# A change to a kernel

A Trainium2 kernel in raw Bass. Each change is traced through the code before it is run; then its result is given, and at the end why.

## The inputs

From the reference program:

~~~python
D_MODEL = 1024
BATCH = 1
SEQ = 512
DEPTH = 2
N_EVEN = (DEPTH + 1) // 2
N_ODD = DEPTH // 2
F32 = jnp.float32
NORM_EPS = 1e-6
D_FF = 2816
CONV_WIDTH = 4
LRU_WIDTH = D_MODEL // 2
LRU_BLOCKS = 8
LRU_BLOCK = LRU_WIDTH // LRU_BLOCKS
LRU_C = 8.0
RWKV_WIDTH = D_MODEL // 2
RWKV_HEADS = 8
RWKV_HEAD_DIM = RWKV_WIDTH // RWKV_HEADS
DECAY_RANK = 64
ICLR_RANK = 64
GATE_RANK = 128
RWKV_GN_EPS = 64e-5
SHIFT_WIDTH = 3 * RWKV_WIDTH + DECAY_RANK + ICLR_RANK + GATE_RANK
AB_IN = 2 * LRU_WIDTH + SHIFT_WIDTH
AB_MIX = LRU_WIDTH + RWKV_WIDTH
DN_HEADS = 8
DN_HEAD_DIM = 128
DN_WIDTH = DN_HEADS * DN_HEAD_DIM
DN_CHUNK = 64
C_IN = 4 * DN_WIDTH + 2 * DN_HEADS
kernel_name = 'hybrid_rglru_rwkv7_gdn_macaron'
~~~

The reference program's inputs, by name, type and shape:

~~~text
x: float32 [1, 512, 1024]
ffn_norm: float32 [2, 2, 1024]
ffn_w_gate: float32 [2, 2, 1024, 2816]
ffn_w_up: float32 [2, 2, 1024, 2816]
ffn_w_down: float32 [2, 2, 2816, 1024]
mix_norm: float32 [2, 1024]
final_norm: float32 [1024]
ab_w_in: float32 [1, 1024, 2816]
lru_conv_w: float32 [1, 4, 512]
lru_conv_b: float32 [1, 512]
lru_gate_a_w: float32 [1, 8, 64, 64]
lru_gate_a_b: float32 [1, 512]
lru_gate_x_w: float32 [1, 8, 64, 64]
lru_gate_x_b: float32 [1, 512]
lru_a_param: float32 [1, 512]
rwkv_mu: float32 [1, 1792]
rwkv_w0: float32 [1, 512]
rwkv_w2: float32 [1, 64, 512]
rwkv_a0: float32 [1, 512]
rwkv_a2: float32 [1, 64, 512]
rwkv_g2: float32 [1, 128, 512]
rwkv_k_k: float32 [1, 512]
rwkv_k_a: float32 [1, 512]
rwkv_r_k: float32 [1, 8, 64]
rwkv_ln_w: float32 [1, 512]
rwkv_ln_b: float32 [1, 512]
ab_w_out: float32 [1, 1024, 1024]
c_w_in: float32 [1, 1024, 4112]
dn_conv_w: float32 [1, 4, 3072]
dn_A_log: float32 [1, 8]
dn_dt_bias: float32 [1, 8]
dn_norm: float32 [1, 128]
c_w_out: float32 [1, 1024, 1024]
~~~

## The kernel

This version passes the check below. Parts that the changes do not touch are left out, as marked.

~~~python
from contextlib import ExitStack, contextmanager
import concourse.bass as bass
import numpy as np
from concourse import mybir
ALU = mybir.AluOpType
ACT = mybir.ActivationFunctionType
F32 = mybir.dt.float32
F32R = mybir.dt.float32r
P = 128
SEQ = 512
D_MODEL = 1024
D_FF = 2816
KB = D_MODEL // P
FB = D_FF // P
HALF_FB = FB // 2
# ... lines 16 to 18 left out
C_ORDER = [b + h for p in range(4) for b in (8, 0, 16) for h in (2 * p, 2 * p + 1)] + list(range(24, 32))
CHUNK = 64
NCHUNK = SEQ // CHUNK
TT = SEQ // P
HEADS = 8
RING = 4
SPLIT = 2
UNIT = HALF_FB * P
EPS = 1e-6
# ... lines 28 to 39 left out
NPARAM = sum(n for _, n in PARAMS.values())
# ... lines 41 to 55 left out
        self.eng, self.sem, self.base, self.n = eng, sem, 0, 0
# ... lines 57 to 66 left out
        self.name, self.sem, self.base = name, sem, base
    def __call__(self, n):
        return self.sem, self.base + n
def layout(inputs):
    v = {k: np.asarray(a) for k, a in inputs.items()}
    def cols(a):
        return a.reshape(-1, P).transpose(1, 0)
    def blocks(w):
# ... lines 75 to 91 left out
    down = np.stack([blocks(w) for w in v["ffn_w_down"].reshape(4, D_FF, D_MODEL)])
# ... lines 93 to 106 left out
def hybrid_trunk_kernel(nc, x, params, const, w_gate, w_up, w_down, ab_in, ab_out, lru_a, lru_x,
                        rwkv_wa, rwkv_g, c_in, c_tail, c_out, out, plan=("ffn0", "ab", "ffn1", "ffn2", "c", "ffn3")):
    units, base = [], {}
    for phase in plan:
        base[phase] = len(units)
# ... lines 112 to 121 left out
    n_units = len(units)
    norm_of = {phase: n for n, phase in enumerate(plan)}
    n_norms = len(plan) + 1
    norm_cols = []
    for phase in plan:
# ... lines 127 to 132 left out
    with ExitStack() as ctx:
# ... lines 134 to 141 left out
        X_AT = 0
        H_AT = X_AT + KB * SEQ
        ACT_AT = H_AT + 2 * KB * SEQ
        RAW_AT = ACT_AT + 2 * FB * SEQ
        WS_AT = RAW_AT + RING * UNIT
        TMP_AT = WS_AT + 2 * SPLIT * UNIT
        RSTD_AT = TMP_AT + 4 * SEQ
        ACC_AT = RSTD_AT + SEQ
        CONST_AT = ACC_AT + SEQ
        PARAM_AT = CONST_AT + NCONST
        X = at("X", X_AT, [P, KB, SEQ])
        H = at("H", H_AT, [P, 2, KB, SEQ], F32R)
        H_PARTS = (H[:, 0], H[:, 1])
        HF = at("HF", H_AT, [P, KB, SEQ])
        A = at("A", ACT_AT, [P, 2, FB, SEQ], F32R)
        RAW = at("RAW", RAW_AT, [P, RING, UNIT])
        WS = at("WS", WS_AT, [P, 2, SPLIT, UNIT], F32R)
        GS = at("GS", TMP_AT, [P, 2, SEQ])
        US = at("US", TMP_AT + 2 * SEQ, [P, 2, SEQ])
        RSTD = at("RSTD", RSTD_AT, [P, SEQ])
        ACC = at("ACC", ACC_AT, [P, SEQ])
        CST = at("CST", CONST_AT, [P, NCONST])
        PRM = at("PRM", PARAM_AT, [P, NPARAM])
        def con(name):
            i = CONSTS.index(name) * P
            return CST[:, i:i + P]
# ... lines 168 to 173 left out
        PS = ctx.enter_context(nc.psum_tensor("banks", [P, 8, SEQ], F32))
        BANK = [PS[:, i, :] for i in range(8)]
        GATE, UP, DOWN, SQ = BANK[0:2], BANK[2:4], BANK[4:6], BANK[6]
# ... lines 177 to 182 left out
        lo_ready = sem("weights_lo_ready")
        unit_done = sem("unit_done")
# ... lines 185 to 188 left out
        x_ready, sq_ready, acc_ready = pair_of("x_ready"), pair_of("sq_ready"), pair_of("acc_ready")
        hw_ready, hhi_ready, h_ready = pair_of("hw_ready"), pair_of("hhi_ready"), pair_of("h_ready")
        sum_ready, rms_ready, rstd_ready = sem("sum_ready"), sem("rms_ready"), sem("rstd_ready")
        acc_clear = sem("acc_clear")
        out_ready, stored = sem("out_ready"), sem("stored")
# ... lines 194 to 226 left out
        INV = [{k: at(f"{k}{b}", RAW_AT + (5 * b + n) * SEQ, [P, NCHUNK, CHUNK]) for n, k in enumerate(("TT", "TM", "XX", "XT", "IU"))}
               for b in range(2)]
        TKM = [at(f"TKM{b}", TMP_AT + b * SEQ, [P, NCHUNK, CHUNK]) for b in range(2)]
        MKM = [at(f"MKM{b}", TMP_AT + (2 + b) * SEQ, [P, NCHUNK, CHUNK]) for b in range(2)]
        STAGE = at("STAGE", RAW_AT + 10 * SEQ, [P, 1, SEQ])
        TMPQ = quad("TMPQ", TMP_AT)
        PAD = at("PAD", TMP_AT, [P, 2, 516])
        SPARE_AT = (PARAM_AT + NPARAM + 7) // 8 * 8
        G2 = at("G2", SPARE_AT, [P, SEQ])
        SMALL = at("SMALL", SPARE_AT + SEQ, [P, 16, 4])
# ... lines 237 to 243 stand in the diff
        def ab_bank(t):
            return BANK[t if t < 4 else t % 2]
        def aux_bank(m):
            return BANK[(4, 5, 6, 7, 2, 3)[m % 6]]
        def ab_place(t):
            if t < 6:
                return LOW[:, :] if t == 4 else ACC[:, :]
# ... lines 251 to 253 left out
        before_ab = plan[plan.index("ab") - 1] if "ab" in plan else None
# ... lines 255 to 308 left out
        HALF_BANK = TT * CHUNK
        def two_banks(first, rows=slice(0, P), upper=False):
# ... lines 311 to 319 left out
        def by_head(t, rows=slice(0, P), cols=slice(0, CHUNK)):
# ... lines 321 to 327 left out
        def head_block(first, rows, e, upper=False):
            at_col = HALF_BANK * upper + e % TT * CHUNK
# ... lines 330 to 339 left out
        def odd_sums(n):
            return 4 * n - 1 if n else 0
# ... lines 342 to 396 left out
        def last_use(eng, phase):
            if phase.startswith("ffn"):
                for j in range(2):
                    eng.wait_ge(us_ready[j], (ffn_index[phase] + 1) * (FB // 2))
# ... lines 401 to 403 left out
        def _(sp):
            def load(u, slot, src, cols):
                if fits(u - RING + 1):
                    sp.wait_ge(lo_ready, u - RING + 1)
                sp.dma_start(RAW[:, slot, 0:cols], src).then_inc(w_landed[slot], 16)
            sp.dma_start(PRM[:, :], params).then_inc(x_landed[0], 16)
            load(0, 0, *units[0])
            for i in range(KB // 2):
                sp.dma_start(X[:, 2 * i:2 * i + 2, :], x[:, 2 * i:2 * i + 2, :]).then_inc(x_landed[i], 16)
# ... lines 413 to 415 left out
            sp.dma_start(CST[:, :], const).then_inc(landed, 16)
            for phase in plan:
                u0 = base[phase]
                if phase.startswith("ffn"):
# ... lines 420 to 426 left out
                    u1 = u0 + 2 * FB
                    with sp.Fori(0, KB // 2) as i:
# ... lines 429 to 431 left out
                else:
                    count = AB_BLOCKS if phase == "ab" else C_BLOCKS
                    for j in range(count + KB):
                        if phase == "ab" and j == RING:
                            sp.wait_ge(unit_done, u0)
                            for half in range(2):
                                rows = slice(half * CHUNK, (half + 1) * CHUNK)
                                sp.wait_ge(lw_zero, 1)
                                for k, w in enumerate((lru_a, lru_x)):
                                    sp.dma_start(LW[rows, k, :, rows], w[half]).then_inc(small_weights, 16)
                            sp.dma_start(WA2[:, :], rwkv_wa).then_inc(small_weights, 16)
                            sp.dma_start(G2[:, :], rwkv_g).then_inc(small_weights, 16)
                        if phase == "c" and j == RING:
                            sp.wait_ge(unit_done, u0)
                            sp.dma_start(CT[:, :, :], c_tail).then_inc(c_tail_landed.sem, 16)
                        if phase == "ab" and j == count:
# ... lines 448 to 457 stand in the diff
                s = c % SPLIT
                high, low = weights or (WS[:, 0, s], WS[:, 1, s])
                pe.wait_ge(lo_ready, c + 4 * i + 1)
                for j, r in enumerate(rows):
                    cols = slice((at_col + j) * P, (at_col + j + 1) * P)
                    if norm is not None:
                        pe.wait_ge(h_ready[r % 2], KB // 2 * norm + r // 2 + 1)
                    if ready is not None:
                        ready(r)
                    upper, lower = (part[r] if isinstance(part, list) else part[:, r, :] for part in src)
                    pe.matmul(bank[:, :], high[:, cols], upper, start=first and j == 0, stop=False)
                    pe.matmul(bank[:, :], high[:, cols], lower, start=False, stop=False)
                    mm = pe.matmul(bank[:, :], low[:, cols], upper,
                                   start=False, stop=last and j == len(rows) - 1)
                if done:
                    mm.then_inc(unit_done, 1)
            def first_two(phase, banks):
                c, n = base[phase], norm_of[phase]
                unit(banks[0], c, 0, H_PARTS, range(KB - 1), True, False, norm=n, done=False)
                unit(banks[1], c + 1, 0, H_PARTS, range(2), True, False, norm=n, done=False)
                unit(banks[0], c, 0, H_PARTS, [KB - 1], False, True, norm=n, at_col=KB - 1)
                unit(banks[1], c + 1, 0, H_PARTS, range(2, KB - 2), False, False, at_col=2, done=False)
# ... lines 480 to 490 left out
            def norm_sum(n):
                if n:
                    pe.wait_ge(ones_split, 1)
                    pe.wait_ge(sum_lo, n)
                    pe.wait_ge(rms_ready, n)
                    pe.matmul(SQ[:, :], ONES_R[:, :], SUM_HI[:, :], start=True, stop=False)
                    pe.matmul(SQ[:, :], ONES_R[:, :], SUM_LO[:, :], start=False, stop=True).then_inc(sum_ready, 1)
                    return
                pe.wait_ge(landed, 16)
                pe.wait_ge(acc_ready[0], 4)
                pe.wait_ge(acc_ready[1], 3)
                pe.wait_ge(sq_ready[1], 4)
                pe.matmul(SQ[:, :], con("ones"), ACC[:, :], start=True, stop=False)
                pe.matmul(SQ[:, :], con("ones"), US[:, 1, :], start=False, stop=True).then_inc(sum_ready, 1)
            def ffn_up(phase, i, j):
                q = ffn_index[phase] * (FB // 2)
# ... lines 507 to 509 left out
                unit(GATE[j], c, i, H_PARTS, range(KB), True, True)
                if fits(q + i):
                    pe.wait_ge(us_ready[j], q + i)
                unit(UP[j], c + 1, i, H_PARTS, range(KB), True, True)
            def ffn_down(phase, i, j, first=False):
                c = base[phase] + 2 * FB + 2 * j
                pe.wait_ge(x_ready[j], KB // 2 * (norm_of[phase] + 1) + i)
                for k in range(2):
                    if first:
                        for b in range(2):
# ... lines 520 to 525 stand in the diff
            four_ways = [(r, crossed(r) if c >= TT else r, c) for k in range(TT) for c in (k, TT + k) for r in (lo_half, hi_half)]
            def tokens_turned(first, src, b, upper, across):
                for r, a, c in four_ways:
                    tr = pe.matmul(head_block(first, a if across else r, c, upper), src[r, b, c * CHUNK:(c + 1) * CHUNK],
                                   con("ident")[r, r], start=True, stop=True)
                tr.then_inc(tr_mm, 1)
            def pe_first_u(q, z):
                w = INV[z]
# ... lines 534 to 572 left out
            def mix_out(phase, ready):
                n, c = norm_of[phase], base[phase] + AB_BLOCKS
                def rows_of(m, rows, wait):
                    more = (MORE_HI[:, m - 2], MORE_LO[:, m - 2]) if m in (2, 3) else None
                    unit(BANK[4 + m] if m < 4 else DOWN[m % 2], c + m, 0, (MIX_HI, MIX_LO), rows, rows[0] == 0, rows[-1] == KB - 1,
                         ready=ready if wait else None, at_col=rows[0], done=rows[-1] == KB - 1, weights=more)
# ... lines 579 to 587 left out
                for m in range(4, KB):
                    pe.wait_ge(x_ready[m % 2], KB // 2 * (n + 1) + (m // 2 if m >= 6 else 1))
                    rows_of(m, range(KB), False)
            for phase in plan:
                if phase.startswith("ffn"):
                    q = ffn_index[phase] * (FB // 2)
                    if q:
                        pe.wait_ge(gs_ready[0], q)
                        pe.wait_ge(us_ready[0], q)
                    if base[phase]:
                        first_two(phase, (GATE[0], UP[0]))
                        ffn_up(phase, 0, 1)
                    else:
                        first_units(phase)
                    with pe.Fori(1, FB // 2) as i:
                        for j in range(2):
# ... lines 604 to 612 stand in the diff
                    def aux_free(m):
                        if m in (4, 5):
                            pe.wait_ge(z_read, m - 1)
                        for name, first, count in ((gate_read, 0, 8), (low_read, 8, 8), (ss_max, 16, 4), (tr_read, 20, 4)):
                            if first <= m - 6 < first + count:
                                pe.wait_ge(name, m - 6 - first + 1)
                    def gates(k):
# ... lines 620 to 623 left out
                    for t in range(2, AB_BLOCKS):
                        if t >= 4:
                            pe.wait_ge(z_read, t - 3 if t < 6 else t - 1)
                        unit(ab_bank(t), u0 + t, 0, H_PARTS, range(KB), True, True)
# ... lines 628 to 761 left out
                    def scan_block(b, rows, upper=False):
                        at_col = HALF_BANK * upper + b // 2 * CHUNK
# ... lines 764 to 806 left out
                    for b in range(4):
                        pe.wait_ge(out_read, b + 1)
                        pe.matmul(BANK[b][:, :], con("ones_half"), YF[:, b, :], start=True, stop=True).then_inc(mean_mm, 1)
# ... lines 810 to 821 left out
                if phase == "c":
                    n, u0 = norm_of[phase], base[phase]
                    dense = iter(range(4 * C_BLOCKS))
                    def slot():
# ... lines 826 to 828 left out
                        unit(c_bank(t), u0 + t, 0, H_PARTS, (2 * k, 2 * k + 1), k == 0, k == 3, norm=n if t == 0 else None,
                             at_col=2 * k, done=k == 3)
# ... lines 831 to 847 left out
                        pe.matmul(BANK[7][:, 192:224], con("ones"), flat_g, start=True, stop=True).then_inc(gcum_mm.sem, 1)
# ... lines 849 to 882 left out
                    blocks = [(r, e, slice(e * CHUNK, (e + 1) * CHUNK)) for e in range(NCHUNK) for r in (lo, hi)]
# ... lines 884 to 893 left out
                    def core(p):
                        K, QQ, V = KQV[p % 2]
                        cols = [slice(j * P, (j + 1) * P) for j in range(TT)]
# ... lines 897 to 1052 left out
                    def mixed_rows(m, rows):
                        if m < 2 and rows[0] == 0:
                            pe.wait_ge(*c_z(C_BLOCKS - 1 + m))
                        if m >= 4:
                            pe.wait_ge(x_ready[m % 2], KB // 2 * (n + 1) + (m // 2 if m >= 6 else 1))
                        more = (MORE_C_HI[:, m - 2], MORE_C_LO[:, m - 2]) if m in (2, 3) else None
                        unit(BANK[(0, 1, 3, 6)[m]] if m < 4 else DOWN[m % 2], u0 + C_BLOCKS + m, 0, (C_HI, C_LO), rows, rows[0] == 0,
                             rows[-1] == KB - 1, ready=head_split if m == 0 else None, at_col=rows[0], done=rows[-1] == KB - 1, weights=more)
                    for m in range(2):
                        mixed_rows(m, range(5))
                    heads_back(3)
                    for m in range(2):
                        mixed_rows(m, (5,))
                    mixed_rows(2, range(6))
                    for m in range(3):
# ... lines 1068 to 1088 stand in the diff
                cols = units[c][1]
                act.wait_ge(w_landed[c % RING], 16 * (c // RING + i + 1))
                if done is not None:
                    act.wait_ge(unit_done, done)
                elif fits(c + 4 * i - SPLIT + 1):
                    act.wait_ge(unit_done, c + 4 * i - SPLIT + 1)
                act.activation(WS[:, 0, c % SPLIT, 0:cols] if dst is None else dst, RAW[:, c % RING, 0:cols], ACT.Copy).then_inc(hi_ready, 1)
            def square(n, i, j):
                if j == 0 and fits(KB // 2 * n + i):
                    act.wait_ge(acc_ready[0], KB // 2 * n + i)
                if j == 1 and fits(odd_sums(n) + i):
                    act.wait_ge(acc_ready[1], odd_sums(n) + i)
                    if n:
                        act.wait_ge(sum_ready, n)
                act.activation(US[:, j, :], X[:, 2 * i + j, :], ACT.Square).then_inc(sq_ready[j], 1)
            def residual(n, i, j):
                act.wait_ge(x_ready[j], KB // 2 * n + i + 1)
                square(n, i, j)
                if n < n_norms - 1:
                    act.wait_ge(hw_ready[j], KB // 2 * n + i + 1)
                    act.activation(H[:, 0, 2 * i + j, :], GS[:, j, :], ACT.Copy).then_inc(hhi_ready[j], 1)
            def sum_split(n):
                act.wait_ge(acc_ready[1], odd_sums(n + 1))
                last_use(act, plan[n - 1])
                act.activation(SUM_HI[:, :], ACC[:, :], ACT.Copy).then_inc(sum_hi, 1)
            def root(n):
                act.wait_ge(sum_ready, n + 1)
                act.activation(RSTD[:, :], SQ[:, :], ACT.Sqrt, bias=EPS, scale=1.0 / D_MODEL).then_inc(rms_ready, 1)
# ... lines 1117 to 1120 left out
            def ffn_hi(phase, i, j):
                q = ffn_index[phase] * (FB // 2) + i
                act.wait_ge(prod_ready[j], q + 1)
                act.activation(A[:, 0, 2 * i + j, :], US[:, j, :], ACT.Copy).then_inc(ahi_ready[j], 1)
# ... lines 1125 to 1158 left out
            for i in range(KB // 2):
                act.wait_ge(x_landed[i], 32 if i == 0 else 16)
                for j in range(2):
                    w = norm_cols[0] + 2 * i + j
                    act.activation(H[:, 0, 2 * i + j, :], X[:, 2 * i + j, :], ACT.Copy,
                                   scale=PRM[:, w:w + 1]).then_inc(hhi_ready[j], 1)
# ... lines 1165 to 1176 left out
            for phase in plan:
                if base[phase]:
                    if norm_of[phase] == 1:
                        act.activation(ONES_R[:, :], con("ones"), ACT.Copy).then_inc(ones_split, 1)
# ... lines 1181 to 1183 left out
                if phase.startswith("ffn"):
# ... lines 1185 to 1193 left out
                    def down(i, j):
                        for k in range(2):
                            split_next(base[phase] + 2 * FB + 2 * j + 2 + k, i)
                        residual(norm_of[phase] + 1, i, j)
# ... lines 1198 to 1204 left out
                    with act.Fori(1, FB // 2 - 1) as i:
                        for j in range(2):
                            up(i, j)
                    i = FB // 2 - 1
# ... lines 1209 to 1214 left out
                    with act.Fori(0, KB // 2 - 1) as i:
                        for j in range(2):
                            down(i, j)
                    if phase == before_ab:
                        ap = PRM[:, PARAMS["lru_a_param"][0]:PARAMS["lru_a_param"][0] + 4]
                        step.link(act.activation(SMALL[:, 0, :], ap, ACT.Abs))
                        act.activation(SMALL[:, 1, :], SMALL[:, 0, :], ACT.Exp, scale=-1.0).then_inc(sp_act, 1)
                        act.wait_ge(sp_vec, 1)
                        act.activation(SMALL[:, 3, :], SMALL[:, 2, :], ACT.Ln).then_inc(sp_act, 1)
# ... lines 1224 to 1230 stand in the diff
                        for b in range(4):
                            act.wait_ge(gate_mm, 4 * k + b + 1)
                            act.activation((RG, IG)[k][:, b, :], aux_bank(4 * k + b)[:, :], ACT.Sigmoid,
                                           bias=par(("lru_gate_a_b", "lru_gate_x_b")[k], b)).then_inc(gate_read, 1)
                    def decays(b):
                        for k in range(2):
                            m = 2 * b + k
                            act.wait_ge(small_mm, m + 1)
                            act.activation((SIG, AL)[k][:, b, :], aux_bank(8 + m)[:, :], ACT.Sigmoid,
                                           bias=par(("rwkv_w0", "rwkv_a0")[k], b)).then_inc(low_read, 1)
                    def conv_start(t):
                        act.wait_ge(z_read, t + 1)
                        act.activation(XC[:, t, :], PAD[:, t % 2, 3:3 + SEQ], ACT.Identity, scale=par("lru_conv_w", 12 + t),
                                       bias=par("lru_conv_b", t)).then_inc(conv_begun, 1)
                    for t in range(1, AB_BLOCKS):
# ... lines 1246 to 1252 left out
                        if 4 <= t < 18:
# ... lines 1254 to 1256 left out
                            act.activation(ab_place(t), PAD[:, t % 2, 3:3 + SEQ], ACT.Copy,
                                           scale=KEEP[:, ab_mix(t):ab_mix(t) + 1]).then_inc(z_kept, 1)
# ... lines 1259 to 1273 left out
                        if t == 8:
                            sigmoids(1)
                            act.wait_ge(p_ready, 2)
                            act.activation(ACC[:, :], ACC[:, :], ACT.Sigmoid).then_inc(low_ready, 1)
                            step.wait()
                            act.activation(CUM[:, :, :], LA[:, :, :], ACT.Square).then_inc(lru_sq, 1)
                        if t == 9:
# ... lines 1281 to 1283 left out
                            act.activation(LU[:, :, :], LU[:, :, :], ACT.Sqrt).then_inc(lru_root, 1)
                        if t == 11:
                            decays(3)
                        if t == 10:
                            act.wait_ge(p_ready, 6)
                            for b in range(4):
                                act.activation(KKSQ[:, b, :], KF[:, b, :], ACT.Square, scale=par("rwkv_k_k", b)).then_inc(kk_sq, 1)
                        if t == 13:
# ... lines 1292 to 1294 left out
                            act.activation(KN[:, :, :], KN[:, :, :], ACT.Exp, scale=-0.5,
                                           bias=float(10 * np.log(2.0))).then_inc(inv_norm_ready, 1)
                        if t == 14:
                            act.wait_ge(cum_ready, 1)
                            act.activation(PINV[:, :, :], CUM[:, :, :], ACT.Exp, scale=DECAY_C).then_inc(exp_ready, 1)
                        if t == 15:
                            act.wait_ge(exp_ready, 1)
                            act.wait_ge(cum_ready, 2)
                            act.activation(CUM[:, :, :], CUM[:, :, :], ACT.Exp, scale=-DECAY_C).then_inc(exp_ready, 1)
                            act.activation(CPRE[:, :, :], CPRE[:, :, :], ACT.Exp, scale=-DECAY_C).then_inc(exp_ready, 1)
                    act.wait_ge(unit_done, u0 + AB_BLOCKS)
# ... lines 1306 to 1315 left out
                    for b in range(4):
                        act.wait_ge(dev_ready, b + 1)
                        act.activation(TMPQ[:, b, :], DF[:, b, :], ACT.Square).then_inc(out_sq_ready, 1)
                    for b in range(4):
                        act.wait_ge(out_sq_mm, b + 1)
                        act.activation(TMPQ[:, b, :], BANK[4 + b][:, :], ACT.Ln, scale=1.0 / CHUNK, bias=64e-5).then_inc(logs_ready, 1)
                    act.wait_ge(logs_ready, 4)
                    act.activation(TMPQ[:, :, :], TMPQ[:, :, :], ACT.Exp, scale=-0.5).then_inc(decay_ready, 1)
# ... lines 1324 to 1326 left out
                if phase == "c":
# ... lines 1328 to 1331 left out
                    def piece():
# ... lines 1333 to 1336 left out
                        if k == 1 and 0 <= t < 24:
# ... lines 1338 to 1341 left out
                            act.activation(c_place(t)[:, :], PAD[:, t % 2, 3:3 + SEQ], ACT.Copy,
                                           scale=par("dn_conv_w", 72 + C_ORDER[t])).then_inc(c_tap.sem, 1)
                        u = t - 1
                        if k == 2 and 0 <= u < C_BLOCKS:
# ... lines 1346 to 1348 left out
                            act.activation(TANH[:, :], c_place(u)[:, :] if u < 24 else c_place(u), ACT.Tanh,
                                           scale=0.5).then_inc(c_tanh.sem, 1)
# ... lines 1351 to 1360 left out
                    def roots(p):
# ... lines 1362 to 1368 left out
                        if p < 4:
                            act.activation(SQK, LNK, ACT.Exp, scale=0.5, bias=float(np.log(0.5))).then_inc(c_sqk.sem, 1)
                        if p:
                            act.activation(RN, RN, ACT.Exp, scale=-0.5).then_inc(c_rn.sem, 1)
                    def heads_back(p):
                        for s in range(2):
                            act.wait_ge(*c_ot_mm(2 * p + s + 1))
                            act.activation(O[:, 2 * p + s, :], banks(s)[2][:, :], ACT.Copy, scale=par("dn_norm")).then_inc(c_o.sem, 1)
# ... lines 1377 to 1410 left out
                    def core(p):
# ... lines 1412 to 1416 left out
                                act.activation(C_TTH[r, TT * s:TT * (s + 1), :], CS[s]["TT"][r, :, r], ACT.Copy).then_inc(c_tth.sem, 1)
# ... lines 1418 to 1445 left out
                        act.activation(by_head(C_U21, hi), two_banks(5, hi, upper=True), ACT.Copy, scale=-1.0).then_inc(c_u21.sem, 1)
# ... lines 1447 to 1488 left out
                    for g in range(32):
                        piece()
                        if g == 18:
                            act.wait_ge(*tail_scaled(2))
                            step.link(act.activation(TL[:, 5], TL[:, 4], ACT.Abs))
                            act.activation(TL[:, 6], TL[:, 5], ACT.Exp, scale=-1.0).then_inc(al_act.sem, 1)
                            al = PARAMS["dn_A_log"][0]
                            act.activation(TL[:, 9, 0, :], PRM[:, al:al + HEADS], ACT.Exp).then_inc(al_act.sem, 1)
# ... lines 1497 to 1514 left out
                    split_hi(u0 + C_BLOCKS + 2, 0, done=u0 + C_BLOCKS, dst=MORE_C_HI[:, 0, :])
                    for g in range(4):
                        piece()
                    split_hi(u0 + C_BLOCKS + 3, 0, done=u0 + C_BLOCKS, dst=MORE_C_HI[:, 1, :])
# ... lines 1519 to 1521 left out
                if phase in ("ab", "c"):
                    c0 = base[phase] + (AB_BLOCKS if phase == "ab" else C_BLOCKS)
                    act.wait_ge(mixer_done[phase], 1)
                    for m in range(KB):
                        if m < 2:
                            split_hi(c0 + m + 4, 0, done=c0 + m + 1)
                        elif m in (4, 5):
                            split_hi(c0 + m + 2, 0)
# ... lines 1530 to 1537 stand in the diff
                pool.wait_ge(sq_ready[j], KB // 2 * n + i + 1)
                if j == 0 and fits(odd_sums(n) + i):
                    pool.wait_ge(acc_ready[1], odd_sums(n) + i)
                if j == 1:
                    pool.wait_ge(acc_ready[0], KB // 2 * n + i + 1)
                pool.tensor_tensor(ACC[:, :], ACC[:, :], US[:, j, :], ALU.add).then_inc(acc_ready[j], 1)
            def clear(n):
                if n:
                    pool.wait_ge(sum_ready, n)
                pool.memset(ACC[:, :], 0.0).then_inc(acc_clear, 1)
                pool.wait_ge(acc_clear, n + 1)
            def squares(n):
# ... lines 1550 to 1552 left out
                with pool.Fori(1, KB // 2 - 1) as i:
# ... lines 1554 to 1556 left out
                if 0 < n < n_norms - 1:
                    pool.wait_ge(h_ready[1], KB // 2 * (n + 1))
                    residual(n, KB // 2 - 1, 1)
            def triangle(q, z):
# ... lines 1561 to 1564 left out
                pool.tensor_tensor(w["TM"][:, :, :], w["TT"][:, :, :], half("ident"), ALU.subtract).then_inc(tm_ready[z], 1)
# ... lines 1566 to 1581 left out
            def stage(q, l):
                if l == 1:
                    pool.wait_ge(hi_ready, base["ab"] + AB_BLOCKS)
                    pool.wait_ge(lo_ready, base["ab"] + AB_BLOCKS)
# ... lines 1586 to 1591 left out
            for phase in plan:
                if phase == "ab":
                    pool.wait_ge(unit_done, base[phase])
# ... lines 1595 to 1616 left out
                if phase == "c":
                    pool.wait_ge(unit_done, base[phase])
                    pool.memset(XTF_C[:, :, :], 0.0).then_inc(c_xtf_zero.sem, 1)
                    for p in range(HEADS // 2):
# ... lines 1621 to 1625 left out
                        pool.tensor_tensor(C_TM[:, :, :], C_TM[:, :, :], half("ident"), ALU.subtract).then_inc(c_tm.sem, 1)
# ... lines 1627 to 1648 left out
        def _(vec):
            def split_more(c, m, high, low):
                vec.wait_ge(hi_ready, c + m + 1)
                vec.tensor_tensor(low[:, m - 2, :], RAW[:, (c + m) % RING, 0:KB * P], high[:, m - 2, :].bitcast(F32),
                                  ALU.subtract).then_inc(lo_ready, 1)
            def split_lo(c, i):
                cols = units[c][1]
                vec.wait_ge(hi_ready, c + 4 * i + 1)
                vec.tensor_tensor(WS[:, 1, c % SPLIT, 0:cols], RAW[:, c % RING, 0:cols],
                                  WS[:, 0, c % SPLIT, 0:cols].bitcast(F32), ALU.subtract).then_inc(lo_ready, 1)
# ... lines 1659 to 1663 left out
            def residual_add(n, i, j, bank, factor, done):
                vec.wait_ge(unit_done, done)
                vec.scalar_tensor_tensor(X[:, 2 * i + j, :], bank[:, :], factor, X[:, 2 * i + j, :],
                                         ALU.mult, ALU.add).then_inc(x_ready[j], 1)
            def residual_split(n, i, j):
                q = KB // 2 * n + i
                vec.wait_ge(x_ready[j], q + 1)
# ... lines 1671 to 1679 left out
            def inverse_root(n):
                vec.wait_ge(rms_ready, n + 1)
                vec.reciprocal(RSTD[:, :], RSTD[:, :]).then_inc(rstd_ready, 1)
            def scaled(phase, i, j, k):
                q = ffn_index[phase] * (FB // 2) + i
                vec.wait_ge(unit_done, base[phase] + 4 * i + 2 * j + k + 1)
# ... lines 1686 to 1689 left out
            def product(phase, i, j):
# ... lines 1691 to 1693 left out
                vec.tensor_tensor(US[:, j, :], GS[:, j, :], US[:, j, :], ALU.mult).then_inc(prod_ready[j], 1)
# ... lines 1695 to 1717 left out
            for i in range(KB // 2):
                for j in range(2):
# ... lines 1720 to 1724 left out
                    vec.sem_inc(x_ready[j], 1)
                if i == 0:
                    split_lo(1, 0)
            def square_added(i, j):
                vec.wait_ge(sq_ready[j], i + 1)
                if j == 0 and i:
                    vec.wait_ge(acc_ready[1], i)
                if j == 1:
                    vec.wait_ge(acc_ready[0], i + 1)
                vec.tensor_tensor(ACC[:, :], ACC[:, :], US[:, j, :], ALU.add).then_inc(acc_ready[j], 1)
# ... lines 1735 to 1741 left out
            for phase in plan:
                if base[phase]:
                    vec.wait_ge(sum_hi, norm_of[phase])
                    vec.tensor_tensor(SUM_LO[:, :], ACC[:, :], SUM_HI[:, :].bitcast(F32), ALU.subtract).then_inc(sum_lo, 1)
                split_lo(base[phase] + 2 if base[phase] else 3, 0)
                inverse_root(norm_of[phase])
                vec.wait_ge(rstd_ready, norm_of[phase] + 1)
                if phase.startswith("ffn"):
# ... lines 1750 to 1760 left out
                    def down(i, j):
                        c = base[phase] + 2 * FB + 2 * j
                        split_next(c + 2, i)
                        residual_add(norm_of[phase] + 1, i, j, DOWN[j], 0.5, c + 4 * i + 2)
                        split_next(c + 3, i)
                        if norm_of[phase] + 1 < n_norms - 1:
                            residual_split(norm_of[phase] + 1, i, j)
# ... lines 1768 to 1772 left out
                    for j in range(2):
                        up(FB // 2 - 1, j, base[phase] + 4 * (FB // 2 - 1))
                    with vec.Fori(0, KB // 2 - 1) as i:
                        for j in range(2):
                            down(i, j)
                    if phase == before_ab:
                        mu = PARAMS["rwkv_mu"][0]
                        step.inc(vec.tensor_scalar(KEEP[:, :], PRM[:, mu:mu + 14], -1.0, 1.0, ALU.mult, ALU.add))
                        S = [SMALL[:, k, :] for k in range(16)]
                        vec.wait_ge(sp_act, 1)
                        step.link(vec.tensor_scalar(S[2], S[1], 1.0, None, ALU.add))
# ... lines 1784 to 1786 left out
                        step.link(vec.tensor_tensor(S[4], S[4], S[5], ALU.add))
                        step.link(vec.reciprocal(S[6], S[4]))
                        vec.wait_ge(sp_act, 2)
                        step.link(vec.tensor_tensor(S[7], S[3], S[5], ALU.add))
                        step.link(vec.tensor_tensor(S[7], S[7], S[1], ALU.mult))
                        step.link(vec.tensor_tensor(S[7], S[7], S[6], ALU.mult))
                        ap = PRM[:, PARAMS["lru_a_param"][0]:PARAMS["lru_a_param"][0] + 4]
                        step.link(vec.tensor_scalar(S[8], ap, -1.0, 0.0, ALU.mult, ALU.max))
                        step.link(vec.tensor_tensor(S[7], S[7], S[8], ALU.add))
# ... lines 1796 to 1802 stand in the diff
                    vec.wait_ge(sum_ready, n + 1)
                    vec.memset(PAD[:, :, 0:3], 0.0).then_inc(pad_zero, 1)
                    vec.wait_ge(pad_zero, 1)
                    def z_block(t):
                        if t >= 20:
                            vec.wait_ge(silu_done, t - 19)
                        vec.wait_ge(unit_done, u0 + t + 1)
                        vec.tensor_tensor(PAD[:, t % 2, 3:3 + SEQ], ab_bank(t)[:, :], RSTD[:, :], ALU.mult).then_inc(z_read, 1)
                    def conv(t):
                        pad, dst = PAD[:, t % 2, :], XC[:, t, :]
                        vec.wait_ge(conv_begun, t + 1)
                        for k in (2, 1, 0):
                            ins = vec.scalar_tensor_tensor(dst, pad[:, k:k + SEQ], par("lru_conv_w", 4 * k + t), dst,
                                                           ALU.mult, ALU.add)
# ... lines 1817 to 1820 left out
                    def shift(t):
                        dst = ab_place(t)
                        vec.wait_ge(z_kept, t - 3)
                        vec.scalar_tensor_tensor(dst, PAD[:, t % 2, 2:2 + SEQ], par("rwkv_mu", ab_mix(t)), dst,
                                                 ALU.mult, ALU.add).then_inc(p_ready, 1)
# ... lines 1826 to 1844 left out
                    for t in range(6, AB_BLOCKS):
# ... lines 1846 to 1853 left out
                        if t == 9:
                            vec.wait_ge(lru_sq, 1)
                            vec.scalar_tensor_tensor(flat(LU), flat(CUM), 1.0, flat(LU), ALU.add, ALU.mult).then_inc(lru_u2, 1)
# ... lines 1857 to 1952 left out
                    for c in range(NCHUNK):
                        if c:
                            g = GT[:, :, c * CHUNK:(c + 1) * CHUNK]
                            vec.wait_ge(predict_mm, c)
                            vec.tensor_tensor(by_pair(g), by_pair(g), scan_banks(), ALU.add).then_inc(predict_added, 1)
                        if c < NCHUNK - 1:
                            kept = BANK[2][:, 0:4 * CHUNK].rearrange("p (b v) -> p b v", v=CHUNK)
                            if c:
# ... lines 1961 to 1963 left out
                                vec.tensor_tensor(SDEC[:, :, :], SDEC[:, :, :], kept, ALU.add).then_inc(kept_read, 1)
# ... lines 1965 to 1973 left out
                    for b in range(4):
                        vec.wait_ge(out_mm, b + 1)
                        vec.tensor_tensor(YF[:, b, :], BANK[4 + b][:, :], YI[:, b, :], ALU.add).then_inc(out_read, 1)
                    for b in range(4):
                        vec.wait_ge(mean_mm, b + 1)
                        vec.wait_ge(out_read, b + 1)
                        vec.scalar_tensor_tensor(DF[:, b, :], BANK[b][:, :], -1.0 / CHUNK, YF[:, b, :],
                                                 ALU.mult, ALU.add).then_inc(dev_ready, 1)
# ... lines 1982 to 1990 left out
                    for b in range(4):
# ... lines 1992 to 1994 left out
                        vec.scalar_tensor_tensor(YF[:, b, :], DF[:, b, :], par("rwkv_ln_b", b), BANK[b][:, :],
                                                 ALU.add, ALU.mult).then_inc(mixed_ready, 1)
# ... lines 1997 to 2002 left out
                if phase == "c":
# ... lines 2004 to 2044 left out
                    def piece():
# ... lines 2046 to 2066 left out
                        if k == 3 and dst is not None:
                            step.wait()
                            vec.scalar_tensor_tensor(dst[:, :], pad[:, 0:SEQ], par("dn_conv_w", C_ORDER[t]), dst[:, :],
                                                     ALU.mult, ALU.add).then_inc(c_conv.sem, 1)
                        u = t - 1
                        if k == 3 and 0 <= u < C_BLOCKS:
                            x_ = KQV[u // 6 % 2][u % 6 // 2][u % 2][:, :] if u < 24 else GATE_C[:, u % 4, :]
                            vec.wait_ge(*c_tanh(u + 1))
                            vec.scalar_tensor_tensor(x_, TANH[:, :], 1.0, x_, ALU.add, ALU.mult).then_inc(c_silu.sem, 1)
# ... lines 2076 to 2086 left out
                    def query_norms(p):
                        vec.wait_ge(*c_qsq(2 * p + 2))
                        vec.tensor_scalar(QN[p % 2], QUERY_SUMS, 4 * EPS, P * EPS, ALU.add, ALU.mult).then_inc(c_qn.sem, 1)
                    def out_sums(p):
# ... lines 2091 to 2095 left out
                        vec.scalar_tensor_tensor(OV, OSS, 1.0 / P, QN[p % 2], ALU.mult, ALU.add).then_inc(c_ov.sem, 1)
# ... lines 2097 to 2119 left out
                    def core(p):
                        K, QQ, V = KQV[p % 2]
                        cols = [slice(j * P, (j + 1) * P) for j in range(TT)]
# ... lines 2123 to 2131 left out
                                ins = vec.scalar_tensor_tensor(CS[s]["TT"][:, j, :], b1[:, c], BR2[p % 2][:, s, j:j + 1],
                                                               CS[s]["DT"][:, j, :], ALU.mult, ALU.mult)
# ... lines 2134 to 2191 left out
                        for k in range(2):
                            for s in range(2):
# ... lines 2194 to 2196 left out
                                vec.tensor_tensor(CS[s]["NS"][:, k + 1, :], CS[s]["NS"][:, k + 1, :], b2[:, cols[2 + k]],
                                                  ALU.add).then_inc(c_state.sem, 1)
# ... lines 2199 to 2202 left out
                    for g in range(32):
# ... lines 2204 to 2210 left out
                        if g == 29:
                            vec.wait_ge(*gcum_mm(1))
                            vec.tensor_copy(GSUM, BANK[7][:, 128:160].rearrange("p (t h) -> p t h", t=TT)).then_inc(gtok_ready.sem, 1)
                            vec.tensor_copy(TL[:, 19], BANK[7][:, 192:224].rearrange("p (t h) -> p t h", t=TT)).then_inc(gtok_ready.sem, 1)
# ... lines 2215 to 2237 left out
                if phase in ("ab", "c"):
                    c0 = base[phase] + (AB_BLOCKS if phase == "ab" else C_BLOCKS)
                    for m in range(KB):
                        bank = BANK[(0, 1, 3, 6)[m]] if phase == "c" and m < 4 else BANK[4 + m] if phase == "ab" and m < 4 else DOWN[m % 2]
                        if m in (4, 5):
                            split_lo(c0 + m + 2, 0)
                        residual_add(norm_of[phase] + 1, m // 2, m % 2, bank, 1.0, c0 + m + 1)
                        if m < 2:
                            split_lo(c0 + m + 4, 0)
                        elif m >= 6 and c0 + m + 2 < n_units:
                            split_lo(c0 + m + 2, 0)
# ... lines 2249 to 2266 stand in the diff
    from concourse import mybir as _mybir
    from concourse.bass_utils import run_bass_kernel_spmd as _run
    arrays = layout(inputs)
    nc = _bacc.Bacc("TRN2", target_bir_lowering=False, num_devices=1)
    args = [nc.dram_tensor(f"in_{k}", a.shape, _mybir.dt.from_np(a.dtype), kind="ExternalInput").ap()
            for k, a in arrays.items()]
    args.append(nc.dram_tensor("out_0_dram", (KB, P, SEQ), _mybir.dt.float32, kind="ExternalOutput").ap())
# ... lines 2274 to 2276 left out
    return _np.ascontiguousarray(got.reshape(D_MODEL, SEQ).transpose(1, 0)).reshape(1, SEQ, D_MODEL)
~~~

## The check

Each version is built for the chip and then run in the instruction-level simulator with its race detector on. The run must end, and the outputs must be finite and agree with the reference within bounds. A version can fail by a data race, a semaphore race, a deadlock, NaN or inf, wrong values, a read of memory that it has not written, or a refusal by the build. The simulator fills memory that was never written with NaN and refuses most reads of bytes that still belong to an earlier tile. The race detector takes semaphore waits and drains, with what follows from them, as order. Queue order serves between TensorE's matmuls and transposes, except in the row-tile case below; on another engine it does not order a compute instruction's write after an earlier compute instruction's read, whatever the distance. It also counts as data races, when nothing orders them, two engines on one PSUM bank and 32-partition quadrant, reads included; two matmuls from different row tiles of one tiling mode into one bank and quadrant; and two Pool instructions in which different Q7 cores both read or both write the same 16 partitions, the cores being counted from each operand's start partition. A wait on an engine's compute instruction covers its earlier compute instructions. Most reads of SBUF or PSUM bytes last written under another tensor's name are refused, padding included.

## Change 1, to the kernel above

~~~diff
--- before.py
+++ after.py
@@ -237,7 +237,9 @@
         PEND = at("PEND", SPARE_AT + SEQ + 64, [P, 4, NCHUNK])
         SDEC = at("SDEC", SPARE_AT + SEQ + 96, [P, 4, CHUNK])
         KEEP = at("KEEP", SPARE_AT + SEQ + 96 + 4 * CHUNK, [P, 14])
-        LAST_ROOT, LAST_RSTD, LAST_SUM, ROWS = SMALL[:, 0, :], SMALL[:, 1, :], SMALL[:, 3, :], GATE[0]
+        LAST_ROOT, LAST_RSTD, LAST_SUM, FIRST_SUM = SMALL[:, 0, :], SMALL[:, 1, :], SMALL[:, 3, :], SMALL[:, 4, :]
+        LAST_ROWS, LAST_HALVES = (GATE[0], GATE[1]), (DOWN[1][:, 0:SEQ // 2], UP[1][:, 0:SEQ // 2])
+        HALF_TOKENS = [(slice(h * SEQ // 2, (h + 1) * SEQ // 2), slice(h * TT // 2, (h + 1) * TT // 2)) for h in range(2)]
         first_sums, first_copied, sums_added, rows_ready = (sem(k) for k in ("first_sums", "first_copied", "sums_added", "rows_ready"))
         LRU_SCALE = SMALL[:, 15, :]
         LRU_NSCALE = SMALL[:, 14, :]
@@ -448,10 +450,11 @@
                             for s in range(2):
                                 sp.wait_ge(xx_mm[s], 10)
                         load(u0 + j, (u0 + j) % RING, *units[u0 + j])
-            for m in range(KB):
-                sp.wait_ge(out_ready, m + 1)
-                sp.dma_start(out[m], HF[:, m, :]).then_inc(stored, 16)
-            sp.wait_ge(stored, 16 * KB)
+            for h, (tokens, _) in enumerate(HALF_TOKENS):
+                for m in range(KB):
+                    sp.wait_ge(out_ready, KB * h + m + 1)
+                    sp.dma_start(out[m][:, tokens], HF[:, m, tokens]).then_inc(stored, 16)
+            sp.wait_ge(stored, 16 * 2 * KB)
         @block.tensor
         def _(pe):
             def unit(bank, c, i, src, rows, first, last, norm=None, ready=None, at_col=0, done=True, weights=None):
@@ -520,6 +523,42 @@
                             pe.wait_ge(act_ready[b], ffn_index[phase] * (FB // 2) + (HALF_FB + 1 - b) // 2 if k == 0
                                        else (ffn_index[phase] + 1) * (FB // 2))
                     unit(DOWN[j], c + k, i, (A[:, 0], A[:, 1]), range(k * HALF_FB, (k + 1) * HALF_FB), k == 0, k == 1)
+            def tile_sums(h):
+                pe.wait_ge(sq_ready[1], KB // 2 * (n_norms) + h)
+                for j in (2 * h, 2 * h + 1):
+                    mm = pe.matmul(BANK[7][:, j:j + 1], US[:, 1, j * P:(j + 1) * P], con("ones")[:, 0:1], start=True, stop=True)
+                mm.then_inc(sum_ready, 1)
+            def tile_rows(h):
+                pe.wait_ge(rstd_ready, n_norms + h)
+                for j in (2 * h, 2 * h + 1):
+                    mm = pe.transpose(LAST_ROWS[h][:, j * P:(j + 1) * P], LAST_RSTD[:, j:j + 1].to_broadcast([P, P]), con("ident"))
+                mm.then_inc(rows_ready, 1)
+            def last_block(phase):
+                i, n = KB // 2 - 1, n_norms - 1
+                c = base[phase] + 2 * FB + 4 * i + 2
+                pe.wait_ge(x_ready[1], KB // 2 * n + i)
+                for h in range(2):
+                    tokens = slice(h * SEQ // 2, (h + 1) * SEQ // 2)
+                    unit(LAST_HALVES[h], c, 0, (A[:, 0, :, tokens], A[:, 1, :, tokens]), range(HALF_FB), True, False, done=h == 1)
+                for h in range(2):
+                    tokens = slice(h * SEQ // 2, (h + 1) * SEQ // 2)
+                    for rows in ((range(HALF_FB, FB),) if h == 0 else
+                                 (range(HALF_FB, HALF_FB + 1), range(HALF_FB + 1, HALF_FB + 4), range(HALF_FB + 4, HALF_FB + 8), range(HALF_FB + 8, FB))):
+                        if rows[0] == HALF_FB + 1:
+                            pe.wait_ge(acc_ready[0], 4 * (n + 1))
+                            pe.wait_ge(acc_ready[1], odd_sums(n) + 3)
+                            pe.wait_ge(rms_ready, n)
+                            for j in range(TT):
+                                mm = pe.matmul(SQ[:, j:j + 1], ACC[:, j * P:(j + 1) * P], con("ones")[:, 0:1], start=True, stop=True)
+                            mm.then_inc(first_sums, 1)
+                        if rows[0] == HALF_FB + 4:
+                            tile_sums(0)
+                        if rows[0] == HALF_FB + 8:
+                            tile_rows(0)
+                        unit(LAST_HALVES[h], c + 1, 0, (A[:, 0, :, tokens], A[:, 1, :, tokens]), rows, False, rows[-1] == FB - 1,
+                             at_col=rows[0] - HALF_FB, done=rows[-1] == FB - 1)
+                tile_sums(1)
+                tile_rows(1)
             def chunk_blocks():
                 return [(slice(h * CHUNK, (h + 1) * CHUNK), c) for c in range(NCHUNK) for h in range(2)]
             lo_half, hi_half = slice(0, CHUNK), slice(CHUNK, P)
@@ -604,9 +643,16 @@
                             ffn_up(phase, i, j)
                     ffn_down(phase, 0, 0, first=True)
                     ffn_down(phase, 0, 1)
-                    with pe.Fori(1, KB // 2) as i:
-                        for j in range(2):
-                            ffn_down(phase, i, j)
+                    if phase == plan[-1]:
+                        with pe.Fori(1, KB // 2 - 1) as i:
+                            for j in range(2):
+                                ffn_down(phase, i, j)
+                        ffn_down(phase, KB // 2 - 1, 0)
+                        last_block(phase)
+                    else:
+                        with pe.Fori(1, KB // 2) as i:
+                            for j in range(2):
+                                ffn_down(phase, i, j)
                 if phase == "ab":
                     n, u0 = norm_of[phase], base[phase]
                     first_two(phase, (ab_bank(0), ab_bank(1)))
@@ -1068,21 +1114,6 @@
                         mixed_rows(m, (6, 7))
                     for m in range(3, KB):
                         mixed_rows(m, range(KB))
-            n = n_norms - 1
-            pe.wait_ge(acc_ready[0], 4 * (n + 1))
-            pe.wait_ge(acc_ready[1], odd_sums(n) + 3)
-            pe.wait_ge(rms_ready, n)
-            for j in range(TT):
-                mm = pe.matmul(SQ[:, j:j + 1], ACC[:, j * P:(j + 1) * P], con("ones")[:, 0:1], start=True, stop=True)
-            mm.then_inc(first_sums, 1)
-            pe.wait_ge(sq_ready[1], 4 * (n + 1))
-            for j in range(TT):
-                mm = pe.matmul(BANK[7][:, j:j + 1], US[:, 1, j * P:(j + 1) * P], con("ones")[:, 0:1], start=True, stop=True)
-            mm.then_inc(sum_ready, 1)
-            pe.wait_ge(rstd_ready, n + 1)
-            for j in range(TT):
-                mm = pe.transpose(ROWS[:, j * P:(j + 1) * P], LAST_RSTD[:, j:j + 1].to_broadcast([P, P]), con("ident"))
-            mm.then_inc(rows_ready, 1)
         @block.scalar
         def _(act):
             def split_hi(c, i, done=None, dst=None):
@@ -1224,7 +1255,8 @@
                     for j in range(2):
                         if j == 1 and phase == plan[-1]:
                             act.activation(SMALL[:, 2, :], con("ones")[:, 0:TT], ACT.Sqrt)
-                        down(KB // 2 - 1, j)
+                        if j == 0 or phase != plan[-1]:
+                            down(KB // 2 - 1, j)
                 if phase == "ab":
                     n, u0 = norm_of[phase], base[phase]
                     def sigmoids(k):
@@ -1530,8 +1562,14 @@
                         elif m >= 6 and c0 + m + 2 < n_units:
                             split_hi(c0 + m + 2, 0)
                         residual(norm_of[phase] + 1, m // 2, m % 2)
-            act.wait_ge(sums_added, 1)
-            act.activation(LAST_ROOT, LAST_SUM, ACT.Sqrt, bias=EPS, scale=1.0 / D_MODEL).then_inc(rms_ready, 1)
+            n = n_norms - 1
+            act.wait_ge(acc_ready[1], odd_sums(n) + KB // 2 - 1)
+            act.wait_ge(sum_ready, n)
+            for h, (tokens, tiles_) in enumerate(HALF_TOKENS):
+                act.wait_ge(x_ready[1], KB // 2 * (n + 1) + h)
+                act.activation(US[:, 1, tokens], X[:, KB - 1, tokens], ACT.Square).then_inc(sq_ready[1], 1)
+                act.wait_ge(sums_added, h + 1)
+                act.activation(LAST_ROOT[:, tiles_], LAST_SUM[:, tiles_], ACT.Sqrt, bias=EPS, scale=1.0 / D_MODEL).then_inc(rms_ready, 1)
         @block.gpsimd
         def _(pool):
             def residual(n, i, j):
@@ -1796,7 +1834,8 @@
                         step.link(vec.tensor_scalar(LRU_SCALE, S[7], 8.0, None, ALU.mult))
                         vec.tensor_scalar(LRU_NSCALE, S[7], -8.0, None, ALU.mult).then_inc(sp_vec, 1)
                     for j in range(2):
-                        down(KB // 2 - 1, j)
+                        if j == 0 or phase != plan[-1]:
+                            down(KB // 2 - 1, j)
                 if phase == "ab":
                     n, u0 = norm_of[phase], base[phase]
                     vec.wait_ge(h_ready[1], KB // 2 * (n + 1))
@@ -2249,18 +2288,34 @@
                         if norm_of[phase] + 1 < n_norms - 1:
                             residual_split(norm_of[phase] + 1, m // 2, m % 2)
             n = n_norms - 1
+            def residual_half(h):
+                tokens = HALF_TOKENS[h][0]
+                vec.wait_ge(unit_done, n_units + h)
+                vec.scalar_tensor_tensor(X[:, KB - 1, tokens], LAST_HALVES[h], 0.5, X[:, KB - 1, tokens],
+                                         ALU.mult, ALU.add).then_inc(x_ready[1], 1)
+            def inverse_half(h):
+                tiles_ = HALF_TOKENS[h][1]
+                vec.wait_ge(sum_ready, n + 1 + h)
+                vec.tensor_tensor(LAST_SUM[:, tiles_], FIRST_SUM[:, tiles_], BANK[7][:, tiles_], ALU.add).then_inc(sums_added, 1)
+                vec.wait_ge(rms_ready, n + 1 + h)
+                vec.reciprocal(LAST_RSTD[:, tiles_], LAST_ROOT[:, tiles_]).then_inc(rstd_ready, 1)
+            def normed_half(h, blocks):
+                tokens = HALF_TOKENS[h][0]
+                vec.wait_ge(rows_ready, h + 1)
+                for m in blocks:
+                    w = norm_cols[n] + m
+                    vec.scalar_tensor_tensor(HF[:, m, tokens], X[:, m, tokens], PRM[:, w:w + 1], LAST_ROWS[h][:, tokens],
+                                             ALU.mult, ALU.mult).then_inc(out_ready, 1)
+            residual_half(0)
             vec.wait_ge(first_sums, 1)
-            vec.tensor_copy(LAST_ROOT, SQ[:, 0:TT]).then_inc(first_copied, 1)
+            vec.tensor_copy(FIRST_SUM, SQ[:, 0:TT]).then_inc(first_copied, 1)
             vec.wait_ge(first_copied, 1)
-            vec.wait_ge(sum_ready, n + 1)
-            vec.tensor_tensor(LAST_SUM, LAST_ROOT, BANK[7][:, 0:TT], ALU.add).then_inc(sums_added, 1)
-            vec.wait_ge(rms_ready, n + 1)
-            vec.reciprocal(LAST_RSTD, LAST_ROOT).then_inc(rstd_ready, 1)
-            vec.wait_ge(rows_ready, 1)
-            for m in range(KB):
-                w = norm_cols[n] + m
-                vec.scalar_tensor_tensor(HF[:, m, :], X[:, m, :], PRM[:, w:w + 1], ROWS[:, :],
-                                         ALU.mult, ALU.mult).then_inc(out_ready, 1)
+            inverse_half(0)
+            residual_half(1)
+            normed_half(0, range(2))
+            inverse_half(1)
+            normed_half(0, range(2, KB))
+            normed_half(1, range(KB))
 def kernel(**inputs):
     import numpy as _np
     import concourse.bacc as _bacc
~~~

### Trace

**Step 1, hunks in order.**
- Names: FIRST_SUM = SMALL[:, 4], LAST_ROWS = banks 0 and 1, LAST_HALVES = columns 0:256 of banks 5 and 3, HALF_TOKENS = (0:256, tiles 0:2) and (256:512, tiles 2:4). ROWS goes.
- SP: 16 output DMAs of [P, 256]; out_ready counts to 16, stored to 256.
- PE: tile_sums, tile_rows and last_block are new. The last phase's down loop becomes Fori(1, 3), then (3, 0), then last_block. The old tail is removed.
- ACT: down(3, 1) is skipped in the last phase. The tail squares half of X[:, 7] into US[:, 1] and takes a root, twice.
- DVE: down(3, 1) is skipped. The tail becomes residual_half, inverse_half and normed_half.

**Step 2, units and weights.** With KB = 8, FB = 22, HALF_FB = 11, last_block has i = 3 and c = base + 44 + 12 + 2 = base + 58. An FFN phase has 44 + 16 = 60 units, so c = n_units - 2. `unit(..., c, 0, ...)` waits lo_ready ≥ n_units - 1, then ≥ n_units for c + 1. Do the skipped `down(3, 1)` calls carry these splits? ACT's down(3, 0) passes base + 44 + 2 + k with i = 3, units 58 and 59; DVE's down(3, 0) passes c + 2 and c + 3 with i = 3, the same two. The dropped call names units 60 and 61, past the end of the last phase. Its remaining work is the residual, replaced in the tails. No split is lost.

The slot is c % 2; 4i is even, so slots match the split side.

**Step 3, unit rows.** The k = 0 pass runs rows 0..10 with at_col 0, for h = 0 into bank 5 and h = 1 into bank 3, each with start on its first matmul. Only h = 1 increments: unit_done = n_units - 1. The k = 1 pass, h = 0, runs rows 11..21 with at_col 0 and raises unit_done to n_units. For h = 1 the pieces are [11], [12..14], [15..18], [19..21] with at_col 0, 1, 4, 8: all 11 rows once, right weight columns. `done=rows[-1] == FB - 1` fires on the last piece: n_units + 1. `vec.wait_ge(unit_done, n_units + h)` therefore names exactly each half. The operands `A[:, 0, :, tokens]` index to [P, 256], as does the output; one bank each, legal.

Do the interposed start=True matmuls break the open group in bank 3? They go to banks 6, 7 and 0. The Trainium skill's PSUM page limits the clearing to the output's own 2 KiB bank, so bank 3's bits stay set.

**Step 4, banks at entry.** Bank 5 was read by DVE for (2, 1); `pe.wait_ge(x_ready[1], KB // 2 * n + i)` is 4n + 3, reached after that read. Banks 0, 1 and 3 held gate and up results. The first ffn_down waits act_ready for all of A, `(ffn_index[phase] + 1) * (FB // 2)`; A follows the products, which follow the reads of those banks. Ordered. Bank 6: `rms_ready ≥ n` covers the last root's read.

**Step 5, semaphores of the tail.**
- x_ready[1] is 4n + 3 after (2, 1); the halves make it 4(n+1) and 4(n+1) + 1, which ACT awaits.
- sq_ready[1] is likewise 4n + 3, then 4(n+1) and one more. tile_sums awaits 4·n_norms + h, and n_norms = n + 1, so it agrees.
- sum_ready was n; tile_sums makes n + 1, n + 2. sums_added 1, 2. rms_ready and rstd_ready n + 1, n + 2. rows_ready 1, 2.

Each has a single incrementing engine here, so no alternative increment can satisfy a wait.

**Step 6, deadlock question: PE now blocks inside the last unit.** At rows[0] == 12 PE waits acc_ready[0] ≥ 4(n+1) and acc_ready[1] ≥ odd_sums(n) + 3. These come from ACT's square (3, 0) and Pool, after DVE's residual (3, 0), which needs unit_done = base + 58 only: units 56 and 57, already issued. Pool's squares are partly left out; the old tail waited on the same counts, and Pool is not changed.

At rows[0] == 15 tile_sums(0) needs ACT's first half square, needing residual_half(0), needing unit_done n_units, already incremented. At rows[0] == 19 tile_rows(0) needs rstd n + 1: DVE passes first_sums (issued at 12), sum_ready n + 1 (issued at 15), then rms_ready n + 1 from ACT after sums_added 1. All progress. Afterwards DVE's residual_half(1) awaits the end of the unit; normed_half(0) awaits rows_ready 1, already issued; inverse_half(1) awaits tile_sums(1), which needs ACT's second square after x_ready. tile_rows(1) follows the reciprocal. No cycle.

**Step 7, bank conflicts while engines overlap.**
- Bank 5: DVE reads in residual_half(0); PE never writes it again.
- Bank 3: read after n_units + 1; PE then writes only 7 and 1.
- Bank 7: does tile_sums(1) meet DVE's read of columns 0:2? tile_sums(1) waits for the second square. On ACT that comes after `act.wait_ge(sums_added, h + 1)` with h = 0, and sums_added is raised by that DVE read. Ordered; tile_rows(0)'s wait on rstd_ready orders it as well.
- Banks 0 and 1: DVE reads bank 0 while PE transposes into bank 1. Separate banks, which is what the pair LAST_ROWS gives.
- Bank 6 has no later write.

**Step 8, SBUF.** US[:, 1, 0:256] is rewritten after `acc_ready[1] ≥ odd_sums(n) + 3`, Pool's last read of US[:, 1]. ACT's second half is disjoint from the columns PE reads for j = 0, 1. ACC has its last add before first_sums.

FIRST_SUM is written by `tensor_copy` under SMALL, and first_copied is awaited before it is read. SMALL[:, 4] had earlier use as S[4], whose printed reader is linked through step and long covered by round trips through PE. LAST_SUM, LAST_ROOT and LAST_RSTD are written by half before that half is read; concurrent accesses fall on the other two columns. ACT's preload writes SMALL[:, 2], used by none of these.

X[:, 7]: is DVE's own read after write ordered? residual_half(0) precedes the reciprocal, whose rstd_ready leads to rows_ready 1; half 1 goes likewise through rows_ready 2. The X[:, 6] update reaches DVE through x_ready[0], ACT, Pool and first_sums.

HF overlies H; H's last PE reads precede unit_done. HF halves are stored only after their own out_ready: half 0 makes 1..8 in m order (0..1, then 2..7), half 1 makes 9..16, matching `KB * h + m + 1`.

**Step 9, operands and values.** DVE takes one PSUM input in each new operation: bank 7 with FIRST_SUM, a half bank with X, rows with X. The transposes keep their form; LAST_ROWS[h] is written and read at the same columns, tiles 2h and 2h + 1. Factor 0.5 and the mean's 1/D_MODEL are kept. FIRST_SUM covers blocks 0..6, bank 7 block 7. The result is the same sum.

**Step 10, weighing.** No printed line leads to a failure. The riskiest access is PE's second write into bank 7 beside DVE's read of the first half; `act.wait_ge(sums_added, h + 1)` ahead of the second square closes it. Left-out lines (split_next, squares, any stray use of ROWS) hold the remaining risk. The forecast is that the version passes.

Verdict before the run: it passes the check (chance of passing: 90 in 100).

### Result

The version passed the check.

## Why change 1 passed

A near version failed with a data race:

~~~text
PsumBankConflict: PSUM bank conflict (core 0): DVE READ(banks) and the earlier PE WRITE(banks) both use PSUM bank 5, partitions 0-31, and nothing orders them: the earlier instruction is PE instruction #10761 and engine DVE is only synchronized with PE instructions through #10758.
Prior Instruction I-7904 :  PE Matmult out=[dt.float32@banks_set+2816:[[4096, 128], [1, 256]]] in=[dt.float32r@A_52_set+5888:[[22528, 128], [1, 256]], dt.float32r@WS_54_set+4224:[[5632, 128], [1, 128]]] start_tensor_calc=False stop_tensor_calc=False tile_size=(128, 128) tile_position=(0, 0) 
[cut]
~~~

From that version to this one (the hunks that bear on the fault; 2 others are left out):

~~~diff
--- before.py
+++ after.py
@@ -238,5 +238,6 @@
         SDEC = at("SDEC", SPARE_AT + SEQ + 96, [P, 4, CHUNK])
         KEEP = at("KEEP", SPARE_AT + SEQ + 96 + 4 * CHUNK, [P, 14])
-        LAST_ROOT, LAST_RSTD, LAST_SUM, FIRST_SUM, ROWS = SMALL[:, 0, :], SMALL[:, 1, :], SMALL[:, 3, :], SMALL[:, 4, :], GATE[0]
+        LAST_ROOT, LAST_RSTD, LAST_SUM, FIRST_SUM = SMALL[:, 0, :], SMALL[:, 1, :], SMALL[:, 3, :], SMALL[:, 4, :]
+        LAST_ROWS, LAST_HALVES = (GATE[0], GATE[1]), (DOWN[1][:, 0:SEQ // 2], UP[1][:, 0:SEQ // 2])
         HALF_TOKENS = [(slice(h * SEQ // 2, (h + 1) * SEQ // 2), slice(h * TT // 2, (h + 1) * TT // 2)) for h in range(2)]
         first_sums, first_copied, sums_added, rows_ready = (sem(k) for k in ("first_sums", "first_copied", "sums_added", "rows_ready"))
@@ -537,11 +538,12 @@
                 c = base[phase] + 2 * FB + 4 * i + 2
                 pe.wait_ge(x_ready[1], KB // 2 * n + i)
-                unit(DOWN[1], c, 0, (A[:, 0], A[:, 1]), range(HALF_FB), True, False)
-                pe.wait_ge(lo_ready, c + 2)
-                s = (c + 1) % SPLIT
-                high, low = WS[:, 0, s], WS[:, 1, s]
-                for h, tokens in enumerate((slice(0, SEQ // 2), slice(SEQ // 2, SEQ))):
-                    for r in range(HALF_FB, FB):
-                        if h and r == HALF_FB + 1:
+                for h in range(2):
+                    tokens = slice(h * SEQ // 2, (h + 1) * SEQ // 2)
+                    unit(LAST_HALVES[h], c, 0, (A[:, 0, :, tokens], A[:, 1, :, tokens]), range(HALF_FB), True, False, done=h == 1)
+                for h in range(2):
+                    tokens = slice(h * SEQ // 2, (h + 1) * SEQ // 2)
+                    for rows in ((range(HALF_FB, FB),) if h == 0 else
+                                 (range(HALF_FB, HALF_FB + 1), range(HALF_FB + 1, HALF_FB + 4), range(HALF_FB + 4, HALF_FB + 8), range(HALF_FB + 8, FB))):
+                        if rows[0] == HALF_FB + 1:
                             pe.wait_ge(acc_ready[0], 4 * (n + 1))
                             pe.wait_ge(acc_ready[1], odd_sums(n) + 3)
@@ -550,13 +552,10 @@
                                 mm = pe.matmul(SQ[:, j:j + 1], ACC[:, j * P:(j + 1) * P], con("ones")[:, 0:1], start=True, stop=True)
                             mm.then_inc(first_sums, 1)
-                        if h and r == HALF_FB + 4:
+                        if rows[0] == HALF_FB + 4:
                             tile_sums(0)
-                        if h and r == HALF_FB + 8:
+                        if rows[0] == HALF_FB + 8:
                             tile_rows(0)
-                        cols = slice((r - HALF_FB) * P, (r - HALF_FB + 1) * P)
-                        pe.matmul(DOWN[1][:, tokens], high[:, cols], A[:, 0, r, tokens], start=False, stop=False)
-                        pe.matmul(DOWN[1][:, tokens], high[:, cols], A[:, 1, r, tokens], start=False, stop=False)
-                        mm = pe.matmul(DOWN[1][:, tokens], low[:, cols], A[:, 0, r, tokens], start=False, stop=h == 1 and r == FB - 1)
-                    mm.then_inc(unit_done, 1)
+                        unit(LAST_HALVES[h], c + 1, 0, (A[:, 0, :, tokens], A[:, 1, :, tokens]), rows, False, rows[-1] == FB - 1,
+                             at_col=rows[0] - HALF_FB, done=rows[-1] == FB - 1)
                 tile_sums(1)
                 tile_rows(1)
@@ -2293,5 +2292,5 @@
                 tokens = HALF_TOKENS[h][0]
                 vec.wait_ge(unit_done, n_units + h)
-                vec.scalar_tensor_tensor(X[:, KB - 1, tokens], DOWN[1][:, tokens], 0.5, X[:, KB - 1, tokens],
+                vec.scalar_tensor_tensor(X[:, KB - 1, tokens], LAST_HALVES[h], 0.5, X[:, KB - 1, tokens],
                                          ALU.mult, ALU.add).then_inc(x_ready[1], 1)
             def inverse_half(h):
~~~

The easiest place to break was `residual_half(0)`: DVE reads the first half's sums while PE is still accumulating the second. `LAST_HALVES = (DOWN[1][:, 0:SEQ // 2], UP[1][:, 0:SEQ // 2])` puts the halves in banks 5 and 3. `vec.wait_ge(unit_done, n_units + h)` then releases DVE only when PE has finished with bank 5.

The near version kept both halves in `DOWN[1][:, tokens]`. The reported write starts at 2816 = 5·512 + 256, the second half of bank 5. Its A offset, 5888 = 11·512 + 256, is row 11, second half; the WS offset 4224 is the low part of slot 1. So I-7904 is the third matmul of that row. DVE was synchronized through #10758, and the write is #10761, three later, which fits a wait met by the first half's last matmul. The DVE read is cut from the message; it is likely the one in `residual_half(0)`.

The deciding rule comes from the check and the Trainium skill's page on PSUM: two engines conflict on one bank and 32-partition quadrant even at different columns. That page says silicon raises `PSUM_COLLISION` and colliding reads mostly return wrong data; the near version on a chip is not run.

The trace in hindsight. The forecast was right. Step 7 decided it, with the counts of step 3: "PE never writes it again" for bank 5, and bank 3 read only after n_units + 1. Step 10 ranked bank 7 as riskiest, while the near run failed at bank 5, which step 7 had already closed. The recounts hold: c = base + 58, rows 11, 12..14, 15..18, 19..21, and unit_done n_units - 1, n_units, n_units + 1.

Step 4's release of banks 0, 1 and 3 through the products, step 6's Pool sums and step 2's `split_next` rest partly on left-out lines. The pass settles these in the simulator, along with the doubt about a stray use of ROWS.

To carry over. When a change lets one engine read part of a matmul result while TensorE still accumulates the rest, check that the parts lie in different PSUM banks (or quadrants), since disjoint columns of one bank still collide.
